# A change to a kernel

A Trainium2 kernel in raw Bass. Each change is traced through the code before it is run; then its result is given, and at the end why.

## The inputs

From the reference program:

~~~python
D_MODEL = 1024
BATCH = 1
SEQ = 256
DEPTH = 1
CTX_LEN = 256
GRID_W = 64
D_MIX = 1024
HEAD_DIM = 64
N_Q_HEADS = 8
N_KV_HEADS = 2
Q_PER_KV = N_Q_HEADS // N_KV_HEADS
D_ATTN = N_Q_HEADS * HEAD_DIM
D_KV = N_KV_HEADS * HEAD_DIM
N_GM_GROUPS = 8
GM_GROUP_DIM = 64
D_GM = N_GM_GROUPS * GM_GROUP_DIM
CHUNK = 128
Q_BLOCK = 128
D_IN = D_ATTN + 2 * D_KV + 2 * D_GM
ROPE_THETA = 10000.0
N_EXPERTS = 16
CAPACITY_FACTOR = 2
EXPERT_FF = 2048
EPS = 1e-6
DEPTH_2 = 2
QBLOCK = 128
WINDOW = 128
MLA_HEADS = D_MODEL // 128
MLA_Q_RANK = D_MODEL // 4
MLA_KV_RANK = D_MODEL // 8
MLA_NOPE = 64
MLA_ROPE = 32
MLA_V = 64
SWA_HEADS = D_MODEL // 128
SWA_KV_HEADS = SWA_HEADS // 4
SWA_HEAD_DIM = 64
FOX_HEADS = D_MODEL // 64
FOX_HEAD_DIM = 64
FOX_WIDTH = FOX_HEADS * FOX_HEAD_DIM
FORGET_BIAS_INIT = 2.0
EVEN_WIDTH = MLA_HEADS * MLA_V + SWA_HEADS * SWA_HEAD_DIM
ODD_SPLITS = (FOX_WIDTH, FOX_WIDTH, FOX_WIDTH, FOX_HEADS, FOX_WIDTH)
N_EVEN = (DEPTH_2 + 1) // 2
def setup_inputs(seed=0):
    out = dict(first_inputs(seed))
    for name, value in second_inputs(seed + 1).items():
        if name != "x":
            out[name + "_2"] = value
    return out
def setup_inputs(seed=0):
    import zlib
    import numpy as np
    out = dict(_drawn_inputs(seed))
    spreads = {}
    factors = {'q_gain': 8.0,
     'k_gain': 8.0,
     'v_gain': 3.978,
     'b_s': 4.162,
     'e_g_in_2': 3.283,
     'e_g_q_a_2': 8.0,
     'e_g_kv_a_2': 5.902,
     'e_sinks_2': 16.164,
     'o_g_in_2': 8.0,
     'o_b_f_2': 8.0}
    for name, (base, spread) in spreads.items():
        noise = np.random.default_rng([zlib.crc32(name.encode()), seed]).standard_normal(out[name].shape)
        drawn = base * np.exp(spread * noise) if base else spread * noise
        out[name] = __import__('jax').numpy.asarray(drawn.astype(out[name].dtype))
    for name, factor in factors.items():
        out[name] = (out[name] * factor).astype(out[name].dtype)
    return out
~~~

## The kernel

This version passes the check below. Parts that the changes do not touch are left out, as marked.

~~~python
from contextlib import ExitStack
import numpy as np
import concourse.bass as bass
from concourse import mybir
F32 = mybir.dt.float32
I32 = mybir.dt.int32
F32R = mybir.dt.float32r
ACT = mybir.ActivationFunctionType
ALU = mybir.AluOpType
AX = mybir.AxisListType
P = 128
D = 1024
T = 256
E = 16
# ... lines 15 to 51 left out
class Blank:
    def __getattr__(self, name):
        return self.take
    def take(self, *args, **kw):
        return self
# ... lines 57 to 62 left out
    def mark(self, *names):
        self.n += 1
        for name in names:
            self.events[name] = (self.sem, self.n)
        return self.sem, 1
    def wait_ge(self, *names):
        for name in names:
            if name is None:
                continue
            sem, value = self.events.get(name, (None, 0)) if isinstance(self.e, Blank) else self.events[name]
            if self.passed.get(id(sem), 0) < value:
                self.passed[id(sem)] = value
                self.e.wait_ge(sem, value)
# ... lines 76 to 79 left out
class Banks:
    def __init__(self):
        self.of, self.was = {}, {}
# ... lines 83 to 85 left out
    def take(self, key, group, hold=False):
        i = self.turn.get(group, 0)
        while group[i % len(group)] in self.held:
            i += 1
        self.turn[group] = i + 1
        b = group[i % len(group)]
        self.of[key] = b
        self.was[key] = ("out", self.tenant[b]) if b in self.tenant else None
        self.tenant[b] = key
        if hold:
            self.held.add(b)
        return b
# ... lines 98 to 102 left out
def body(ctx, nc, A, kin, out):
# ... lines 104 to 109 left out
    banks = Banks()
# ... lines 111 to 113 left out
    PS = ctx.enter_context(nc.psum_tensor("PS", [P, 8, 512], F32))
    def sb(name, *shape, dt=F32):
        return ctx.enter_context(nc.sbuf_tensor(name, [P, *shape], dt))
    KC = sb("KC", S_END)
    ident = KC[:, K_ID:K_ID + 128]
# ... lines 119 to 130 left out
    SG = sb("SG", 2, D)
    vgb = SG[:, 0, 0:512]
    sinkb = KC[:, S_SINK:S_SINK + 8]
    bfb = KC[:, S_BF:S_BF + 16]
    bst = SG[:, 1, 0:512].rearrange("p (m i) -> p m i", m=4)
# ... lines 136 to 169 left out
    ALL6 = (0, 1, 2, 3, 4, 5)
    OB = (6, 7)
# ... lines 172 to 249 left out
    KV = reg(9216, 4, 256)
# ... lines 251 to 257 left out
    kh = KV[:, :, 0:128].rearrange("p t (g d) -> p t g d", g=2)
# ... lines 259 to 273 left out
    mixt = [reg(8704, 4, 128), SG[:, 1, 512:1024].rearrange("p (m i) -> p m i", m=4)]
# ... lines 275 to 291 left out
    SEL = reg(11264, 2, E, 32)
# ... lines 293 to 300 left out
    HB = [reg(4096 + 512 * i, 512) for i in range(2)]
# ... lines 302 to 327 left out
    SGT = SG[:].rearrange("p t (a b) -> p (t a) b", a=4)
# ... lines 329 to 348 left out
    def products(key, h, kk, wc, hc, swap=False):
        wh, wl = [w[:, kk, wc] for w in hilo[key]]
        hh, hl = h[0][:, kk, hc], h[1][:, kk, hc]
        return [(wh, hh), (wl, hh), (wh, hl)] if swap else [(hh, wh), (hh, wl), (hl, wh)]
    def out_of(i):
        return ("out", i)
# ... lines 355 to 376 left out
    def transposes(pe, key, group, pieces, parts=P):
        b = banks.take(key, group)
        pe.wait_ge(banks.was[key])
        for i, in_ in enumerate(pieces):
            t = pe.e.transpose(PS[0:parts, b, 128 * i:128 * i + 128], in_, ident)
        t.then_inc(*pe.mark(key))
    def project(pe, key, ukey, h, tile, width, ks=range(8), o=0, final=False, first=()):
        b = banks.take(key, ALL6)
        pe.wait_ge(banks.was[key])
# ... lines 386 to 390 left out
    def straight(pe, key, ukey, h, n2, final=False, ks=range(8)):
        b = banks.take(key, ALL6)
        pe.wait_ge(banks.was[key])
# ... lines 394 to 401 left out
    def copy_out(lane, key, dst, src, *names):
        if lane.name == "dve":
            lane.e.tensor_copy(dst, src).then_inc(*lane.mark(out_of(key), *names))
        else:
            lane.e.activation(dst, src, ACT.Copy).then_inc(*lane.mark(out_of(key), *names))
# ... lines 407 to 448 left out
    def values_flipped(pe, a, step, n, pt, number, value):
        o = (a, "o", step["bank"])
        if step["first"]:
            b = banks.take(o, (OB[step["bank"] % 2],))
# ... lines 453 to 455 left out
        if step["first"]:
            pe.wait_ge(banks.was[o])
# ... lines 458 to 509 left out
    def turned_out(lane, a, n, r, pt, number):
        lane.wait_ge((a, "t", n, r), pt_free(a, n, r, number))
        copy_out(lane, (a, "t", n, r), pt[(2 * n + r) % number], PS[:, banks.of[a, "t", n, r], :])
    def probabilities_out(lane, n, g):
        lane.wait_ge((1, "t", n, g), (1, "pv", n // 2 - 2) if n >= 4 else None)
        copy_out(lane, (1, "t", n, g), PTB[(n // 2) % 2][:, :, g, 128 * (n % 2):128 * (n % 2) + 128],
# ... lines 516 to 533 left out
    def gate_matmuls(pe, a, halves, h):
        for half in halves:
            ukey = (a, f"g{half}")
            for n2 in range(2):
                key = ("gates", a, half, n2)
                for q in range(4):
                    if q == 0:
                        b = banks.take(key, ALL6, hold=True)
                        pe.wait_ge(banks.was[key])
# ... lines 543 to 602 left out
    def pe_program(pe):
        pe.stage("mix")
        pe.wait_ge(("load", "consts"))
        def mod_part(g, j):
            name, n = MODG[g][j], len(MODG[g])
            key, w = ("mod", g), place[name]
            if j == 0:
                banks.take(key, ALL6 if g != "a" else (OB[1],), hold=True)
                pe.wait_ge(banks.was[key], ("cv", 0), ("cv", 1))
# ... lines 612 to 620 left out
        def mod_cols(g):
            key = ("col", g)
            b = banks.take(key, ALL6)
            pe.wait_ge(banks.was[key], out_of(("mod", g)))
# ... lines 625 to 639 left out
        for k in range(8):
            transposes(pe, ("raw", k), ALL6, [(XN if i < 2 else XC)[:, i % 2, 128 * k:128 * k + 128] for i in range(4)])
# ... lines 642 to 645 left out
        for i in range(4):
            banks.take(("kv", i), ALL6, hold=True)
            pe.wait_ge(banks.was["kv", i])
# ... lines 649 to 662 left out
        transposes(pe, "KT", ALL6, [KR[:, i, :] for i in range(4)])
        pe.wait_ge(("qr", 0), ("qr", 1))
        for i in range(2):
            transposes(pe, ("QT", i), ALL6, [QR[:, i, 128 * n:128 * n + 128] for n in range(4)])
        pe.stage("attention")
        def mixed(i):
            b = banks.take(("mixed", i), ALL6)
            pe.wait_ge(banks.was["mixed", i], ("load", "w_s"), ("vn", 0), ("vn", 1))
# ... lines 671 to 678 left out
        def shifted():
            b = banks.take("shift row", ALL6)
            pe.wait_ge(banks.was["shift row"], "b2")
# ... lines 682 to 684 left out
        def shift_spread():
            b = banks.take("shift", ALL6)
            pe.wait_ge(banks.was["shift"], out_of("shift row"))
# ... lines 688 to 713 left out
        for n in range(9):
            if n < 8:
                i, hn = A1[n]
                for g in range(2):
                    banks.take((1, "s", n, g), ALL6)
                for g in range(2):
                    pe.wait_ge(banks.was[1, "s", n, g])
# ... lines 721 to 725 left out
            if n:
                for g in range(2):
                    pe.wait_ge((1, "p", n - 1, g))
                    transposes(pe, (1, "t", n - 1, g), ALL6,
                               [PB[(2 * (n - 1) + g) % 4][:, 128 * s:128 * s + 128] for s in range(4)])
            turn(side)
            if n and n % 2 == 0:
                batch, i = n // 2 - 1, (n - 1) // 4
                if batch % 2 == 0:
                    banks.take((1, "o", i), (OB[i],))
                    pe.wait_ge(banks.was[1, "o", i])
                pe.wait_ge(out_of(("kv", 3)), *[out_of((1, "t", m_, g)) for m_ in (n - 2, n - 1) for g in range(2)])
                for s in range(4):
                    for g in range(2):
                        m = pe.e.matmul(PS[64 * g:64 * g + 64, OB[i], 256 * (batch % 2):256 * (batch % 2) + 256],
                                        KV[:, s, 128 + 64 * g:192 + 64 * g], PTB[batch % 2][:, s, g, :], start=s == 0,
                                        stop=s == 3)
                m.then_inc(*pe.mark((1, "pv", batch), *([(1, "o", i)] if batch % 2 else [])))
        rest(side)
        out_part(3, True)
        shift_spread()
        pe.stage("router")
        def logits(n2):
            pe.wait_ge(("x1", n2), "wra")
            for k in (2 * n2, 2 * n2 + 1):
                for i in range(2):
                    m = pe.e.matmul(PS[:, OB[i], 0:17], XT[:, k, 128 * i:128 * i + 128], wra[:, k, :], start=k == 0,
                                    stop=False)
        def mean_square(sq, first):
            for k in range(2):
                for i in range(2):
                    m = pe.e.matmul(PS[:, OB[i], 0:17], sq[:, 256 * k + 128 * i:256 * k + 128 * i + 128],
                                    last17, start=False, stop=not first and k == 1)
            if not first:
                m.then_inc(*pe.mark("ms2"))
        def x1_back(h):
            for i in range(2):
                transposes(pe, ("x1t", i, h), ALL6, [XT[:, 4 * h + k, 128 * i:128 * i + 128] for k in range(4)])
        for i in range(2):
            banks.take(("ms2", i), (OB[i],))
        for n2 in range(4):
            out_part(n2, False)
            if n2 == 1:
                pe.wait_ge(banks.was["ms2", 0], banks.was["ms2", 1])
            if n2:
                logits(n2 - 1)
            if n2 == 2:
                x1_back(0)
        pe.wait_ge("sqa")
        mean_square(sqa, True)
        logits(3)
        pe.wait_ge(("sq", 3))
        mean_square(sq2[0], False)
        x1_back(1)
        b = banks.take("g2", ALL6)
        pe.wait_ge(banks.was["g2"])
        for h in range(2):
            pe.wait_ge(out_of(("mod", "g")))
            m = pe.e.matmul(PS[64 * h:64 * h + 64, b, :], quarters[:, 2 * h:2 * h + 1].to_broadcast([P, 64]),
                            bm[:, ROW_OF["g"], :], start=True, stop=True)
        m.then_inc(*pe.mark("g2"))
        b = banks.take("affT", ALL6)
        pe.wait_ge(banks.was["affT"], "aff")
        for i in range(2):
            m = pe.e.transpose(PS[0:16, b, 128 * i:128 * i + 128], aff[:, i, :], ident)
        m.then_inc(*pe.mark("affT"))
        b = banks.take("awake", ALL6)
        pe.wait_ge(banks.was["awake"])
        for n in range(36):
            m = pe.e.transpose(PS[:, b, 128 * (n % 4):128 * (n % 4) + 128], ident, ident)
        m.then_inc(*pe.mark(out_of("awake")))
        b = banks.take("post", ALL6)
        pe.wait_ge(banks.was["post"], "pg")
        for i in range(2):
            m = pe.e.transpose(PS[:, b, 16 * i:16 * i + 16], pg[:, 0, 128 * i:128 * i + 128], ident[0:16, 0:16])
        m.then_inc(*pe.mark("post"))
        pe.wait_ge(*[out_of(("x1t", i, h)) for i in range(2) for h in range(2)])
        def gather(q, group):
            e0, e1 = GROUPS[q]
            w = 32 * (e1 - e0)
            for kh in range(2):
                b = banks.take(("xe", q, kh), group)
                pe.wait_ge(banks.was["xe", q, kh], ("sel", 0) if q == 0 else ("sel", 1))
                for kk in range(4):
                    k = 4 * kh + kk
                    for i in range(2):
# ... lines 812 to 818 stand in the diff
            for k in range(4):
                pe.wait_ge(("load", (name, e_, k)))
                for kk in range(2):
                    for j in range(4):
                        m = pe.e.matmul(PS[32 * j:32 * j + 32, b, :], XE[:, 2 * k + kk, 32 * e_:32 * e_ + 32],
                                        place[name, e_, k][:, kk, 512 * j:512 * j + 512], start=(k == 0 and kk == 0),
                                        stop=(k == 3 and kk == 1))
                m.then_inc(*pe.mark(used((name, e_, k)), *([(name, e_)] if k == 3 else [])))
        def scatter(e_):
            pe.wait_ge(("gt", e_), out_of(("w2", e_)))
            if e_ == 0:
                pe.wait_ge(*[banks.was["acc", i, dh] for i in range(2) for dh in range(2)])
            for i in range(2):
                for dh in range(2):
                    m = pe.e.matmul(PS[:, acc[2 * i + dh], :], GT[e_ % 2][64 * dh:64 * dh + 64, 128 * i:128 * i + 128],
                                    YE[e_ % 2][64 * dh:64 * dh + 64, :], start=(e_ == 0), stop=(e_ == E - 1))
                    if e_ == E - 1:
                        m.then_inc(*pe.mark(("acc", i, dh)))
            if e_ < E - 1:
                m.then_inc(*pe.mark(("scatter", e_)))
        for e_ in range(E):
            if e_ == 5:
                b = banks.take("pos", B4)
                pe.wait_ge(banks.was["pos"], "pflt")
                pe.e.transpose(PS[:, b, 0:2], pflt, ident[0:2, 0:2]).then_inc(*pe.mark("pos"))
            for q, (e0, _) in enumerate(GROUPS):
                if e_ == e0:
                    pe.wait_ge(*[out_of(("xe", q, kh)) for kh in range(2)])
            b1 = banks.take(("w1", e_), B4)
            pe.wait_ge(banks.was["w1", e_])
            up("w1", e_, b1)
            b = banks.take(("row", e_), B4)
            pe.wait_ge(banks.was["row", e_], "pg", "pgg")
            pe.e.matmul(PS[:, b, :], ident[0:16, e_:e_ + 1].to_broadcast([16, 128]), pg.rearrange("p a t -> p (a t)"),
                        start=True, stop=True).then_inc(*pe.mark(("row", e_)))
            b3 = banks.take(("w3", e_), B4)
            pe.wait_ge(banks.was["w3", e_])
            if e_:
                scatter(e_ - 1)
            up("w3", e_, b3)
            pe.wait_ge(("hb", e_))
            transposes(pe, ("ht", e_), B4, [HB[e_ % 2][:, 128 * s:128 * s + 128] for s in range(4)])
            b = banks.take(("w2", e_), B4)
            pe.wait_ge(banks.was["w2", e_], out_of(("ht", e_)))
            for j in range(4):
                pe.wait_ge(("load", ("w2", e_, j)))
                for s in range(4):
                    for dh in range(2):
                        q = 64 * dh + 32 * (s % 2)
                        m = pe.e.matmul(PS[q:q + 32, b, :], HT[e_ % 2][:, 128 * s + 32 * j:128 * s + 32 * j + 32],
                                        place["w2", e_, j][:, s, 512 * dh:512 * dh + 512], start=(j == 0 and s < 2),
                                        stop=(j == 3 and s >= 2))
                m.then_inc(*pe.mark(used(("w2", e_, j)), *([("w2", e_)] if j == 3 else [])))
            if e_ < 4:
                gather(e_ + 1, B4)
        scatter(E - 1)
        for i in range(2):
            for dh in range(2):
                banks.release(("acc", i, dh))
        pe.stage("even")
        pe.wait_ge("xf 0", "xf 1")
        for m_ in range(4):
            transposes(pe, ("HE", m_), ALL6, [XF[:, i, 128 * (2 * m_ + kk):128 * (2 * m_ + kk) + 128]
                                              for kk in range(2) for i in range(2)])
        pe.wait_ge(*[out_of(("HE", m_)) for m_ in range(4)])
        for i in range(2):
            project(pe, ("za", i), ("e", "a"), HE, i, 416, final=i == 1)
        for n2 in range(2):
            straight(pe, ("qst", n2), ("e", "qs"), HE, n2, final=n2 == 1)
        b = banks.take("kst", ALL6)
        pe.wait_ge(banks.was["kst"])
        for k in range(8):
            pe.wait_ge(("split", ("e", "kvs"), k))
            for m_, (l_, r_) in enumerate(products(("e", "kvs"), HE, k, slice(0, 128), slice(0, 256), swap=True)):
                m = pe.e.matmul(PS[:, b, 0:256], l_, r_, start=(k == 0 and m_ == 0), stop=(k == 7 and m_ == 2))
        m.then_inc(*pe.mark("kst"))
        for i in range(2):
            project(pe, ("vs", i), ("e", "kvs"), HE, i, 128, o=128, final=i == 1)
        pe.wait_ge("za norm")
        for kk in range(3):
            transposes(pe, ("ct", kk), ALL6, [ZA[:, i, 128 * kk:128 * kk + 128] for i in range(2)])
        pe.wait_ge(*[out_of(("ct", kk)) for kk in range(3)])
# ... lines 901 to 910 left out
        for src, name in ((QK, "QMT"), (KM, "KMT")):
            pe.wait_ge("qk" if name == "QMT" else "km")
            for hp in range(4):
                transposes(pe, (name, hp), ALL6, [src[:, i, 2 * hp + hh, :] for hh in range(2) for i in range(2)], parts=96)
        for n in range(len(A2) + 1):
            if n < len(A2):
                step, i, nk = A2[n], A2[n]["i"], A2[n]["nk"]
                for r in range(2):
                    banks.take(("e", "s", n, r), ALL6)
                for r in range(2):
                    pe.wait_ge(banks.was["e", "s", n, r])
# ... lines 922 to 936 left out
            if n:
                for r in range(2):
                    pe.wait_ge(("e", "p", n - 1, r))
                    transposes(pe, ("e", "t", n - 1, r), ALL6,
# ... lines 941 to 957 left out
        for m_ in range(4):
            transposes(pe, ("HO", m_), ALL6, [XN4[:, i, 128 * (2 * m_ + kk):128 * (2 * m_ + kk) + 128]
                                              for kk in range(2) for i in range(2)])
# ... lines 961 to 968 left out
        b = banks.take("cumulated", ALL6)
        pe.wait_ge(banks.was["cumulated"], "log f")
# ... lines 971 to 973 left out
        b = banks.take("flT", ALL6)
        pe.wait_ge(banks.was["flT"], out_of("cumulated"))
        for i in range(2):
            m = pe.e.transpose(PS[0:16, b, 128 * i:128 * i + 128], fl[:, i, :], ident)
# ... lines 978 to 987 left out
        for n in range(len(A3) + 1):
            if n < len(A3):
                step, i, nk = A3[n], A3[n]["i"], A3[n]["nk"]
                for r in range(2):
                    banks.take(("o", "s", n, r), ALL6)
                for r in range(2):
                    pe.wait_ge(banks.was["o", "s", n, r])
# ... lines 995 to 1003 left out
            if n:
                for r in range(2):
                    pe.wait_ge(("o", "p", n - 1, r))
                    transposes(pe, ("o", "t", n - 1, r), ALL6,
# ... lines 1008 to 1017 left out
    def by_quarters(pe, key, lr, first):
        b = banks.take((key, "part"), ALL6)
        pe.wait_ge(banks.was[key, "part"], *first)
# ... lines 1021 to 1027 left out
        b2 = banks.take(key, ALL6)
        pe.wait_ge(banks.was[key], out_of((key, "part")))
# ... lines 1030 to 1032 left out
    def dve_program(dve):
# ... lines 1034 to 1044 left out
        for k in range(0, 8, 2):
            dve.wait_ge(("raw", k))
            copy_out(dve, ("raw", k), RAW[:, :, k, :], PS[:, banks.of["raw", k], :].rearrange("p (r t) -> p r t", r=2))
# ... lines 1048 to 1104 left out
        dve.settle(dve.e.tensor_tensor(kh, kh, bc(rsk.rearrange("p (t g) -> p t g", g=2), [P, 4, 2, 64], 3), ALU.mult), "kn")
# ... lines 1106 to 1108 left out
        rope(dve, "kr l", krh[:, 0:2, :, 0:32], krh[:, 0:2, :, 32:64], kh[:, 0:2, :, 0:32], kh[:, 0:2, :, 32:64],
             kt_(0), kt_(1), kt_(2), kt_(3), (rt[:, 0], rt[:, 1]))
        dve.e.tensor_tensor(krh[:, 2:4, :, :], kh[:, 2:4, :, :], bc(kgb, [P, 2, 2, 64], 1, 1),
# ... lines 1112 to 1137 left out
        copy_out(dve, "KT", KT, PS[:, banks.of["KT"], :])
        dve.wait_ge(("QT", 1))
        copy_out(dve, ("QT", 1), QT[:, 1, :], PS[:, banks.of["QT", 1], :])
# ... lines 1141 to 1159 left out
        def beside():
# ... lines 1161 to 1182 left out
            copy_out(dve, "shift row", bbs[0:1, :], PS[0:1, banks.of["shift row"], 0:16])
# ... lines 1184 to 1186 left out
        def outputs_low(i):
            c = slice(128 * i, 128 * i + 128)
            dve.wait_ge(("MT hi", i))
            dve.e.tensor_tensor(MT[1][:, 0:4, c], PS[:, OB[i], :].rearrange("p (n q) -> p n q", n=4),
# ... lines 1191 to 1193 left out
        for n in range(9):
            if n < 8:
                i, hn = A1[n]
                for g in range(2):
                    idx = 8 * i + 4 * g + hn
                    c = slice(idx, idx + 1)
                    dve.wait_ge((1, "s", n, g))
                    dve.settle(dve.e.tensor_reduce(mx1[:, c], PS[:, banks.of[1, "s", n, g], :], AX.X, ALU.max))
                    dve.e.tensor_scalar(nm1[:, c], mx1[:, c], -0.125, None, ALU.mult).then_inc(*dve.mark((1, "nm", n, g)))
            turn(side)
            if n:
                probabilities_out(dve, n - 1, 1)
            if n < 8:
                for g in range(2):
                    idx = 8 * i + 4 * g + hn
                    c = slice(idx, idx + 1)
                    dve.wait_ge((1, "e", n, g))
                    dve.settle(dve.e.reciprocal(sm1[:, c], sm1[:, c]))
                    p = PB[(2 * n + g) % 4]
                    dve.e.tensor_scalar(p, p, sm1[:, c], None, ALU.mult).then_inc(*dve.mark((1, "p", n, g)))
            turn(side)
            if n == 5:
                outputs_low(0)
        rest(side)
        outputs_low(1)
        lo_piece(dve, ("out1", 1), 2)
        dve.stage("router")
        for n2 in range(1, 4):
            x1_add(n2, True)
        dve.wait_ge("shift")
        copy_out(dve, "shift", bbs, PS[:, banks.of["shift"], 0:16])
        for n2 in range(4):
            if n2 in (2, 3):
                dve.wait_ge(("sq", n2 - 1))
                dve.settle(dve.e.tensor_tensor(sqa, sqa, sq2[n2 % 2], ALU.add), ("sqa", n2), *(["sqa"] if n2 == 3 else []))
            x1_add(n2, False)
        dve.wait_ge("ms2")
        dve.e.tensor_scalar(rs2.unsqueeze(2), PS[:, OB[0]:OB[1] + 1, 16:17], EPS, None, ALU.add).then_inc(
            *dve.mark("ms2 eps"))
        dve.wait_ge("rs2", out_of("shift"))
        for i in range(2):
            t = dve.e.scalar_tensor_tensor(out=zl[:, i, :], in0=PS[:, OB[i], 0:16],
                                           scalar=rs2[:, i:i + 1], in1=bbs, op0=ALU.mult, op1=ALU.add)
        dve.settle(t, out_of(("ms2", 0)), out_of(("ms2", 1)))
        dve.settle(dve.e.tensor_reduce(mxr, zl, AX.X, ALU.max))
        dve.e.tensor_scalar(mxr, mxr, -1.0, None, ALU.mult).then_inc(*dve.mark("mxr"))
        dve.wait_ge("exp")
        dve.settle(dve.e.reciprocal(rir, smr))
        dve.e.tensor_tensor(aff, aff, bc(rir, [P, 2, 16], 2), ALU.mult).then_inc(*dve.mark("aff"))
        dve.wait_ge("affT")
        cur = PS[0:16, banks.of["affT"], 0:256]
        for r in range(4):
            dve.settle(dve.e.max(m8, cur))
            dve.settle(dve.e.match_replace(wk[r % 2], m8, cur, -1.0))
            cur = wk[r % 2]
        sel = wk[0]
        dve.settle(dve.e.tensor_scalar(sel, wk[1], -1.0, None, ALU.is_equal))
        dve.settle(dve.e.tensor_tensor_scan(cum, sel, sel, 0.0, ALU.add, ALU.bypass))
        dve.e.tensor_tensor(pg[:, 0, :], cum, sel, ALU.mult).then_inc(*dve.mark("pg"))
        dve.e.tensor_tensor(pg[:, 1, :], PS[0:16, banks.of["affT"], 0:256], sel, ALU.mult).then_inc(
            *dve.mark("pgg", out_of("affT")))
        dve.wait_ge("post")
        dve.settle(dve.e.tensor_copy(post, PS[:, banks.of["post"], 0:32].rearrange("p (t e) -> p t e", t=2)), out_of("post"))
        for i in range(2):
            t = dve.e.tensor_scalar(SEL[:, i, 0, :], iota, post[:, i, 0:1], rs2[:, i:i + 1], ALU.is_equal, ALU.mult)
        t.then_inc(*dve.mark(("sel", 0)))
        for i in range(2):
            t = dve.e.tensor_tensor(SEL[:, i, 1:, :], bc(post[:, i, 1:], [P, E - 1, 32], 2), bc(iota, [P, E - 1, 32], 1),
                                    ALU.is_equal)
        dve.settle(t)
        for i in range(2):
            t = dve.e.tensor_scalar(SEL[:, i, 1:, :], SEL[:, i, 1:, :], rs2[:, i:i + 1], None, ALU.mult)
        t.then_inc(*dve.mark(("sel", 1)))
        def gathered(q):
            e0, e1 = GROUPS[q]
            w = 32 * (e1 - e0)
            dve.wait_ge(("xe", q, 1))
            for kk in range(4):
                k = 4 + kk
# ... lines 1273 to 1278 stand in the diff
        dve.wait_ge("g2", ("load", "gt2_b"))
        dve.e.tensor_tensor(G2, PS[:, banks.of["g2"], :], G2, ALU.add).then_inc(*dve.mark(out_of("g2")))
        for e_ in range(E):
            m = e_ % 2
            if e_ == 5:
                angles(dve)
            dve.wait_ge(("row", e_))
            dve.settle(dve.e.tensor_scalar(EQ[m], PS[:, banks.of["row", e_], 0:256], slotc, None, ALU.is_equal))
            if e_ >= 2:
                dve.wait_ge(("scatter", e_ - 2))
            dve.e.tensor_tensor(GT[m], PS[:, banks.of["row", e_], 256:512], EQ[m], ALU.mult).then_inc(
                *dve.mark(("gt", e_), out_of(("row", e_))))
            dve.wait_ge(("w3", e_), out_of(("w1", e_)))
            dve.e.tensor_tensor(HB[m], PS[:, banks.of["w3", e_], :], HB[m], ALU.mult).then_inc(
                *dve.mark(("hb", e_), out_of(("w3", e_))))
            dve.wait_ge(("w2", e_), out_of("g2"))
            dve.e.tensor_tensor(YE[m], PS[:, banks.of["w2", e_], :], G2, ALU.mult).then_inc(*dve.mark(out_of(("w2", e_))))
            if e_ < 4:
                gathered(e_ + 1)
        dve.stage("even")
        for i in range(2):
            for dh in range(2):
                n, c = 2 * dh + i, slice(512 * dh, 512 * dh + 512)
                dve.wait_ge(("acc", i, dh))
                dve.settle(dve.e.tensor_tensor(X[:, i, c], PS[:, banks.of["acc", i, dh], :], SG[:, i, c], ALU.add),
                           out_of(("acc", i, dh)))
                dve.wait_ge(("load", "g_final"))
                dve.e.tensor_tensor(XN3[:, i, c], X[:, i, c], gfb[:, c], ALU.mult).then_inc(*dve.mark(("y", n)))
        lo_piece(dve, ("e", "a"), 0)
        dve.wait_ge("ra", *[("y", n) for n in range(4)])
        dve.e.tensor_scalar(XF[:, 0, :], XN3[:, 0, :], ra_[:, 0:1], None, ALU.mult).then_inc(*dve.mark("xf 0"))
        for c in list(pieces_of(("e", "a")))[1:]:
            lo_piece(dve, ("e", "a"), c)
        def turned_low(name, lo, hi, a_col):
            for m_ in range(4):
                dve.wait_ge((name, "hi", m_))
                for kk in range(2):
                    k = 2 * m_ + kk
                    t = dve.e.scalar_tensor_tensor(out=lo[:, k, :], in0=PS[:, banks.of[name, m_], 256 * kk:256 * kk + 256],
                                                   scalar=a_col[:, k:k + 1], in1=hi[:, k, :].bitcast(F32), op0=ALU.mult,
                                                   op1=ALU.subtract)
                t.then_inc(*dve.mark(out_of((name, m_))))
        turned_low("HE", HE[1], HE[0], c_ge)
        lo_all(dve, ("e", "qs"))
        for i in range(2):
            dve.wait_ge(("za", i), "xf 0", "xf 1")
            copy_out(dve, ("za", i), ZA[:, i, :], PS[:, banks.of["za", i], 0:416])
        dve.wait_ge("rsa")
        for i in range(2):
            dve.e.tensor_scalar(ZA[:, i, 0:256], ZA[:, i, 0:256], rsa[:, 2 * i:2 * i + 1], None, ALU.mult)
            t = dve.e.tensor_scalar(ZA[:, i, 256:384], ZA[:, i, 256:384], rsa[:, 2 * i + 1:2 * i + 2], None, ALU.mult)
        t.then_inc(*dve.mark("za norm"))
        dve.wait_ge(("qst", 1))
        copy_out(dve, ("qst", 1), QST[:, 2:4, :], PS[:, banks.of["qst", 1], :].rearrange("p (n t) -> p n t", n=2))
        dve.wait_ge("kst", *[out_of(("HE", m_)) for m_ in range(4)], "x 0", "x 1")
        for g in range(2):
            for r in range(2):
                t = dve.e.tensor_copy(KST[64 * r:64 * r + 64, g, :], PS[64 * g:64 * g + 64, banks.of["kst"], 0:256])
        t.then_inc(*dve.mark(out_of("kst")))
        for kk in range(3):
            g_ = c_qa[:, kk:kk + 1] if kk < 2 else c_kva
            dve.wait_ge(("ct hi", kk))
            dve.e.scalar_tensor_tensor(out=CT[1][:, kk, :], in0=PS[:, banks.of["ct", kk], 0:256], scalar=g_,
                                       in1=CT[0][:, kk, :].bitcast(F32), op0=ALU.mult,
                                       op1=ALU.subtract).then_inc(*dve.mark(out_of(("ct", kk))))
        kt2 = [rtmp[:, a, 0:2, :] for a in range(2)]
        dve.wait_ge(("rcs", 0), ("rcs", 1), "za norm")
        rope(dve, "kp", KP[:, :, 0:16], KP[:, :, 16:32], ZA[:, :, 384:400], ZA[:, :, 400:416], cs, sn, sn, cs, kt2)
        before = "kp"
        for i in range(2):
            for o, w, h0, hn in ((0, 480, 0, 5), (480, 288, 5, 3)):
                v = PS[:, banks.of["qup", i, o], 0:w].rearrange("p (h d) -> p h d", d=96)
                tm = [rtmp[:, a, 0:hn, :] for a in range(2)]
                dve.wait_ge(("qk", i, o), before)
                rope(dve, out_of(("qup", i, o)), QK[:, i, h0:h0 + hn, 64:80], QK[:, i, h0:h0 + hn, 80:96], v[:, :, 64:80],
                     v[:, :, 80:96], bc(cs[:, i, :], [P, hn, 16], 1), bc(sn[:, i, :], [P, hn, 16], 1),
                     bc(sn[:, i, :], [P, hn, 16], 1), bc(cs[:, i, :], [P, hn, 16], 1), tm)
                before = out_of(("qup", i, o))
        events["qk"] = events[before]
# ... lines 1358 to 1365 left out
        for dst, name in ((QMT, "QMT"), (KMT, "KMT")):
            for hp in (1, 3):
                dve.wait_ge((name, hp), "qk", out_of(("kvup", 1, 1)), "km")
                copy_out(dve, (name, hp), dst[0:96, 2 * hp:2 * hp + 2, :],
# ... lines 1370 to 1409 left out
        def straight_out(name, dst):
            dve.wait_ge((name, 1))
            copy_out(dve, (name, 1), dst[:, 2:4, :], PS[:, banks.of[name, 1], :].rearrange("p (n t) -> p n t", n=2))
        straight_out("q0", QF[:, 0:4, :])
        dve.wait_ge(("forget", "part"))
        copy_out(dve, ("forget", "part"), part, PS[:, banks.of["forget", "part"], 0:256])
# ... lines 1416 to 1437 left out
        copy_out(dve, "cumulated", fl, PS[:, banks.of["cumulated"], 0:32].rearrange("p (t h) -> p t h", t=2))
# ... lines 1439 to 1447 left out
        for h in range(2):
            dve.wait_ge(("vf", h, 1))
            copy_out(dve, ("vf", h, 1), VF[:, 1, 512 * h:512 * h + 512], PS[:, banks.of["vf", h, 1], :])
# ... lines 1451 to 1506 left out
    def act_program(act):
# ... lines 1508 to 1516 left out
        def mod_row(g, before=None):
            act.wait_ge(("mod", g), before)
            copy_out(act, ("mod", g), bm[:, ROW_OF[g], :], PS[:, banks.of["mod", g], :])
        for k in range(1, 8, 2):
            act.wait_ge(("raw", k))
            copy_out(act, ("raw", k), RAW[:, :, k, :], PS[:, banks.of["raw", k], :].rearrange("p (r t) -> p r t", r=2))
# ... lines 1523 to 1530 left out
        for i in range(4):
            act.wait_ge(("kv", i))
            copy_out(act, ("kv", i), KV[:, i, :], PS[:, banks.of["kv", i], 0:256])
# ... lines 1534 to 1550 left out
        copy_out(act, ("QT", 0), QT[:, 0, :], PS[:, banks.of["QT", 0], :])
        act.stage("attention")
        def mixture_high(n):
            act.wait_ge(("mixg", n))
            act.e.activation(MT[0][:, 4:8, 128 * n:128 * n + 128], mixt[n], ACT.Copy).then_inc(*act.mark(("mixg hi", n)))
        def beside():
            for _ in range(5):
                yield
            for i in range(2):
                mixture_high(i)
                yield
            yield
            for c in (4, 6, 0):
                hi_piece(act, ("out1", 0), c)
                yield
            mod_row("a", ("col", "s0"))
            yield
            hi_piece(act, ("out1", 0), 2)
            yield
            hi_piece(act, ("out1", 1), 4)
            yield
            mod_row("g", ("col", "s1"))
            hi_piece(act, ("out1", 1), 6)
            yield
            yield
            for c in (0, 2):
                hi_piece(act, ("out1", 1), c)
                yield
        def outputs_high(i):
            act.wait_ge((1, "o", i))
            act.e.activation(MT[0][:, 0:4, 128 * i:128 * i + 128], PS[:, OB[i], :].rearrange("p (n q) -> p n q", n=4),
                             ACT.Copy).then_inc(*act.mark(("MT hi", i)))
        side = beside()
        act.wait_ge(out_of(("QT", 0)), out_of(("QT", 1)), out_of("KT"), "kr")
        for n in range(9):
            if n < 8:
                i, hn = A1[n]
                for g in range(2):
                    idx = 8 * i + 4 * g + hn
                    c = slice(idx, idx + 1)
                    act.wait_ge((1, "nm", n, g), p_free(1, n, g))
                    act.e.activation(PB[(2 * n + g) % 4], PS[:, banks.of[1, "s", n, g], :], ACT.Exp, bias=nm1[:, c],
                                     scale=0.125, accum_out=sm1[:, c]).then_inc(
                        *act.mark((1, "e", n, g), out_of((1, "s", n, g))))
            turn(side)
            if n:
                probabilities_out(act, n - 1, 0)
            turn(side)
            if n == 5:
                outputs_high(0)
        outputs_high(1)
        rest(side)
        act.stage("router")
        for n2 in range(4):
            act.wait_ge(("x1", n2), ("sqa", 2) if n2 == 3 else None)
            dst = sqa if n2 == 0 else sq2[(n2 - 1) % 2]
            act.e.activation(dst.rearrange("p (k t) -> p k t", k=2), XT[:, 2 * n2:2 * n2 + 2, :], ACT.Square,
                             scale=float(D) ** -0.5).then_inc(*act.mark(("sq", n2)))
        for i in range(2):
            act.wait_ge(("x1t", i, 0))
            copy_out(act, ("x1t", i, 0), SG[:, i, 0:512], PS[:, banks.of["x1t", i, 0], :])
        act.wait_ge("mxr")
        for i in range(2):
            t = act.e.activation(aff[:, i, :], zl[:, i, :], ACT.Exp, bias=mxr[:, i:i + 1], accum_out=smr[:, i:i + 1])
        t.then_inc(*act.mark("exp"))
        for i in range(2):
            act.wait_ge(("x1t", i, 1))
            copy_out(act, ("x1t", i, 1), SG[:, i, 512:1024], PS[:, banks.of["x1t", i, 1], :])
        def tile_squares(ss_, name, off, mark):
            for i in (1, 0):
                for h in range(2):
                    act.wait_ge(out_of((name, h, i)))
                    act.settle(act.e.activation(reg(off, 512), X[:, i, 512 * h:512 * h + 512], ACT.Square,
                                                scale=float(D) ** -0.5, accum_out=ss_[:, 2 * i + h:2 * i + h + 1]),
                               *([(mark, i)] if h else []))
                yield i
        def gathered(q):
            e0, e1 = GROUPS[q]
            w = 32 * (e1 - e0)
            act.wait_ge(("xe", q, 0))
            for k in range(4):
# ... lines 1632 to 1637 stand in the diff
        for e_ in range(E):
            m = e_ % 2
            if e_ == 5:
                for n in range(2):
                    act.wait_ge(("angle", n))
                    act.e.activation(rcs[:, n, :, :], rcs[:, n, :, :], ACT.Sin).then_inc(*act.mark(("rcs", n)))
            act.wait_ge(("w1", e_), ("ht", e_ - 2) if e_ >= 2 else None)
            act.e.activation(HB[m], PS[:, banks.of["w1", e_], :], ACT.Silu).then_inc(*act.mark(out_of(("w1", e_))))
            act.wait_ge(("ht", e_), ("w2", e_ - 2) if e_ >= 2 else None)
            copy_out(act, ("ht", e_), HT[m], PS[:, banks.of["ht", e_], :])
            if e_ < 4:
                gathered(e_ + 1)
        act.stage("even")
        for i in range(2):
            for dh in range(2):
                n, c = 2 * dh + i, slice(512 * dh, 512 * dh + 512)
                act.wait_ge(out_of(("acc", i, dh)))
                act.settle(act.e.activation(reg(0, 512), X[:, i, c], ACT.Square, scale=float(D) ** -0.5,
                                            accum_out=ssx[:, n:n + 1]), *(["ssx"] if n == 3 else []))
                act.wait_ge(("y", n))
                act.settle(act.e.activation(reg(0, 512), XN3[:, i, c], ACT.Square, scale=float(D) ** -0.5,
                                            accum_out=ssy[:, n:n + 1]), *(["ssy"] if n == 3 else []))
        hi_piece(act, ("e", "a"), 0)
        act.wait_ge("ra")
        act.e.activation(XF[:, 1, :], XN3[:, 1, :], ACT.Copy, scale=ra_[:, 1:2]).then_inc(*act.mark("xf 1"))
        for c in list(pieces_of(("e", "a")))[1:]:
            hi_piece(act, ("e", "a"), c)
        def turned_high(name, hi, a_col):
            for m_ in range(4):
                act.wait_ge((name, m_))
                for kk in range(2):
                    k = 2 * m_ + kk
                    t = act.e.activation(hi[:, k, :], PS[:, banks.of[name, m_], 256 * kk:256 * kk + 256], ACT.Identity,
                                         bias=0.0, scale=a_col[:, k:k + 1])
                t.then_inc(*act.mark((name, "hi", m_)))
        turned_high("HE", HE[0], c_ge)
        hi_all(act, ("e", "qs"))
        act.wait_ge("xf 0", "xf 1")
        for i in range(2):
            act.wait_ge(out_of(("za", i)))
            act.settle(act.e.activation(jk, ZA[:, i, 0:256], ACT.Square, scale=1.0 / 16, accum_out=ssa[:, 2 * i:2 * i + 1]))
            act.settle(act.e.activation(jk[:, 0:128], ZA[:, i, 256:384], ACT.Square, scale=128.0 ** -0.5,
                                        accum_out=ssa[:, 2 * i + 1:2 * i + 2]), *(["ssa"] if i else []))
        hi_all(act, ("e", "kvs"))
        act.wait_ge(("qst", 0))
        copy_out(act, ("qst", 0), QST[:, 0:2, :], PS[:, banks.of["qst", 0], :].rearrange("p (n t) -> p n t", n=2))
        hi_all(act, ("qup",))
        hi_all(act, ("kvup",))
        for i in range(2):
            act.wait_ge(("vs", i), ("rcs", 0), ("rcs", 1))
            copy_out(act, ("vs", i), VS[:, i, :], PS[:, banks.of["vs", i], 0:128])
        for kk in range(3):
            g_ = c_qa[:, kk:kk + 1] if kk < 2 else c_kva
            act.wait_ge(("ct", kk))
            act.e.activation(CT[0][:, kk, :], PS[:, banks.of["ct", kk], 0:256], ACT.Identity, bias=0.0,
                             scale=g_).then_inc(*act.mark(("ct hi", kk)))
        hi_all(act, ("e", "g1"))
        act.wait_ge("x 0", "x 1")
        for i in range(2):
            for o, w, h0, hn in ((0, 480, 0, 5), (480, 288, 5, 3)):
                v = PS[:, banks.of["qup", i, o], 0:w].rearrange("p (h d) -> p h d", d=96)
                act.wait_ge(("qup", i, o))
                act.e.activation(QK[:, i, h0:h0 + hn, 0:64], v[:, :, 0:64], ACT.Copy).then_inc(*act.mark(("qk", i, o)))
        for i in range(2):
            for o in range(2):
                v = PS[:, banks.of["kvup", i, o], :].rearrange("p (h d) -> p h d", d=128)
                act.wait_ge(("kvup", i, o))
                act.e.activation(KM[:, i, 4 * o:4 * o + 4, 0:64], v[:, :, 0:64], ACT.Copy)
                act.e.activation(VM[:, i, 4 * o:4 * o + 4, :], v[:, :, 64:128], ACT.Copy).then_inc(
                    *act.mark(out_of(("kvup", i, o))))
        hi_all(act, ("e", "g0"))
        side = gate_act(act, "e", (1, 0), ["x 0", "x 1"], (("out2", 0), ("out2", 1)))
        for _ in range(4):
            turn(side)
        for dst, name in ((QMT, "QMT"), (KMT, "KMT")):
            for hp in (0, 2):
                act.wait_ge((name, hp), "qk", out_of(("kvup", 1, 1)), "km")
                copy_out(act, (name, hp), dst[0:96, 2 * hp:2 * hp + 2, :],
                         PS[0:96, banks.of[name, hp], :].rearrange("p (h t) -> p h t", h=2))
# ... lines 1717 to 1740 left out
        def straight_out(name, dst):
            act.wait_ge((name, 0))
            copy_out(act, (name, 0), dst[:, 0:2, :], PS[:, banks.of[name, 0], :].rearrange("p (n t) -> p n t", n=2))
# ... lines 1744 to 1755 left out
        for h in range(2):
            act.wait_ge(("vf", h, 0))
            copy_out(act, ("vf", h, 0), VF[:, 0, 512 * h:512 * h + 512], PS[:, banks.of["vf", h, 0], :])
# ... lines 1759 to 1777 left out
    def pool_program(pool):
# ... lines 1779 to 1803 left out
        pool.wait_ge(out_of(("xe", 4, 0)), out_of(("xe", 4, 1)))
# ... lines 1805 to 1871 left out
def tiled(inputs):
    def rows(w):
# ... lines 1874 to 1876 left out
    out = {"t_mod": np.stack([flat(rows(inputs["w_mod"][0])[:, :, MOD_AT[n] + 512 * h:MOD_AT[n] + 512 * h + 512])
                              for n, h in MODS])}
    for n, o, w in [("kv", 512, 256), ("q", 0, 512), ("vv", 1280, 512), ("u", 768, 512)]:
        out["t_in_" + n] = flat(rows(inputs["w_in"][0])[:, :, o:o + w])
# ... lines 1881 to 1884 left out
    for n, o, w in [("a", 0, 416), ("qs", 416, 512), ("kvs", 928, 256), ("g1", 1696, 512), ("g0", 1184, 512)]:
        out["t_e_" + n] = flat(rows(inputs["e_w_in_2"][0])[:, :, o:o + w])
    out["t_qup"] = flat(rows(inputs["e_w_q_up_2"][0]))
    out["t_kvup"] = flat(rows(inputs["e_w_kv_up_2"][0]))
    for n, o in [("q0", 0), ("q1", 512), ("k0", 1024), ("k1", 1536), ("v0", 2048), ("v1", 2560), ("g0", 3088), ("g1", 3600)]:
        out["t_o_" + n] = flat(rows(inputs["o_w_in_2"][0])[:, :, o:o + 512])
    for h in range(2):
        for t, n in (("out1", "w_out"), ("out2", "e_w_out_2"), ("out3", "o_w_out_2")):
            a = rows(inputs[n][0])[:, :, 512 * h:512 * h + 512]
# ... lines 1894 to 1937 left out
~~~

## The check

Each version is built for the chip and then run in the instruction-level simulator with its race detector on. The run must end, and the outputs must be finite and agree with the reference within bounds. A version can fail by a data race, a semaphore race, a deadlock, NaN or inf, wrong values, a read of memory that it has not written, or a refusal by the build. The simulator fills memory that was never written with NaN and refuses most reads of bytes that still belong to an earlier tile.

## Change 1, to the kernel above

~~~diff
--- before.py
+++ after.py
@@ -812,7 +812,19 @@
                         m = pe.e.matmul(PS[:, b, w * kk:w * kk + w], SG[:, i, 128 * k:128 * k + 128],
                                         SEL[:, i, e0:e1, :].rearrange("p e s -> p (e s)"), start=(i == 0), stop=(i == 1))
                 m.then_inc(*pe.mark(("xe", q, kh)))
-        gather(0, ALL6)
+        for kh in range(2):
+            b = banks.take(("rows 0", kh), ALL6)
+            pe.wait_ge(banks.was["rows 0", kh], ("sel", 0))
+            for i in range(2):
+                m = pe.e.matmul(PS[0:32, b, :], SEL[:, i, 0, :], SG[:, i, 512 * kh:512 * kh + 512], start=(i == 0),
+                                stop=(i == 1))
+            m.then_inc(*pe.mark(("rows 0", kh)))
+        for kh in range(2):
+            b = banks.take(("xe", 0, kh), OB)
+            pe.wait_ge(banks.was["xe", 0, kh], out_of(("rows 0", kh)))
+            for kk in range(4):
+                m = pe.e.transpose(PS[:, b, 32 * kk:32 * kk + 32], HB[kh][0:32, 128 * kk:128 * kk + 128], ident[0:32, 0:32])
+            m.then_inc(*pe.mark(("xe", 0, kh)))
         pe.stage("experts")
         acc = [banks.take(("acc", i, dh), (4 + 2 * i + dh,), hold=True) for i in range(2) for dh in range(2)]
         def up(name, e_, b):
@@ -1273,6 +1285,8 @@
                 t = dve.e.tensor_scalar(XE[:, k, 32 * e0:32 * e1], PS[:, banks.of["xe", q, 1], w * kk:w * kk + w],
                                         ab[:, 4, k:k + 1], ab[:, 5, k:k + 1], ALU.mult, ALU.add)
             t.then_inc(*dve.mark(out_of(("xe", q, 1))))
+        dve.wait_ge(("rows 0", 1))
+        copy_out(dve, ("rows 0", 1), HB[1][0:32], PS[0:32, banks.of["rows 0", 1], :])
         gathered(0)
         dve.stage("experts")
         dve.wait_ge(out_of(("xe", 0, 0)), out_of(("xe", 0, 1)))
@@ -1632,6 +1646,8 @@
                 t = act.e.activation(XE[:, k, 32 * e0:32 * e1], PS[:, banks.of["xe", q, 0], w * k:w * k + w], ACT.Identity,
                                      bias=ab[:, 5, k:k + 1], scale=ab[:, 4, k:k + 1])
             t.then_inc(*act.mark(out_of(("xe", q, 0))))
+        act.wait_ge(("rows 0", 0))
+        copy_out(act, ("rows 0", 0), HB[0][0:32], PS[0:32, banks.of["rows 0", 0], :])
         gathered(0)
         act.stage("experts")
         act.wait_ge(out_of(("xe", 0, 0)), out_of(("xe", 0, 1)))
~~~

### Trace

1. The diff, hunk by hunk.
 - PE: `gather(0, ALL6)` goes. In its place come two `("rows 0", kh)` groups from ALL6, writing `PS[0:32, b, :]`, and two `("xe", 0, kh)` groups from OB (banks 6, 7), built by four transposes each from `HB[kh][0:32]`.
 - DVE: waits for `("rows 0", 1)`, copies it into `HB[1][0:32]`, then runs `gathered(0)`.
 - ACT: waits for `("rows 0", 0)`, copies it into `HB[0][0:32]`, then runs `gathered(0)`.

2. Algebra of the rows. `matmul(out, lhsT, rhs)` is lhsT.T @ rhs. `SEL[:, i, 0, :]` is [128, 32] and `SG[:, i, 512*kh:512*kh+512]` is [128, 512], so the output is [32 slots, 512 features], one full 2 KiB bank wide. i=0 starts and i=1 stops. For kh=0 the features are 0..511, for kh=1 512..1023. The removed gather computed features by slots from the same two operands. The factor `rs2` is still inside SEL. The rows matmul is the transpose of the former result.

3. Does the transpose restore the layout that `gathered(0)` reads? For kh=0, kk=0, `HB[0][0:32, 0:128]` goes to `PS[:, 6, 0:32]`; kh=0, kk=3 fills columns 96..127. For kh=1, kk=2, HB[1] columns 256..383 are features 768..895, which is k=6, at columns 64..95. ACT reads `w * k`, DVE reads `w * kk` with k = 4 + kk. This needs w = 32, so `GROUPS[0]` must be one expert. GROUPS is left out. However, the old gather for q=0 waited only for `("sel", 0)`, which covers expert 0 alone, and the expert loop calls for groups 1..4 after experts 0..3. Had group 0 been wider, the old code would have read `SEL[:, i, 1:]` unwritten. Width 32 follows.

4. Operand rules. The input has 32 partitions, the identity is `ident[0:32, 0:32]`, the output is 128 by 32 fp32. Everything starts at partition 0. DVE and ACT both read PSUM and write SBUF with 32 partitions and 512 columns on each side. HB already feeds an fp32-identity transpose in the expert loop. Each rows output is 512 fp32, exactly the one-bank limit of the Trainium skill's PSUM page. No operand is illegal.

5. Accumulation bits. The four transposes into bank 6 touch disjoint columns and none accumulates afterwards, so clearing the zero region loses no sum. In a rows bank only one group is open, quadrant 0.

6. Bank rotation. ALL6 handed out two banks for the old gather; it hands out two for rows, so later ALL6 positions are unchanged. The sequence g2, affT, awake, post, rows 0, rows 1 uses six successive turns, distinct unless a held bank is skipped; `was` waits cover whichever tenant is met. The key OB = (6, 7) has its own turn counter. The earlier visible takes use one-element groups `(OB[i],)`. With no hold left on either bank, a first use at turn 0 gives 6 and then 7. A hold on 7 from mod "a" must already be gone, since `(1, "o", 1)` took the group (7,) and would have looped otherwise. Even another turn value gives the two banks in turn, each guarded.

7. Is bank 6 or 7 still being read? Their tenants are `("ms2", 0)` and `("ms2", 1)`. `pe.wait_ge(banks.was["xe", 0, kh], ...)` waits for `out_of(("ms2", i))`, signalled after the `zl` instructions, the last reads of those banks. The `ms2 eps` read comes earlier on DVE. Closed by that wait.

8. The accumulators take 4, 5, 6, 7 after this. For 6 and 7, `was` is now `out_of(("xe", 0, kh))`. `scatter(0)` waits for all four `was` entries before its first matmul, and both `gathered(0)` bodies mark these names. Where banks 4 or 5 belonged to rows, `out_of(("rows 0", kh))` is marked by `copy_out`. B4 takers of a rows bank meet the same mark. No bank is rewritten under a reader.

9. Deadlock. PE: wait sel 0, rows 0, rows 1, wait ACT's copy, xe 0 0, wait DVE's copy, xe 0 1. ACT: the wait for `("rows 0", 0)` stands after the x1t copies, which PE awaits before rows. DVE: after sel 1, which needs nothing newer from PE than `post`. Each engine then waits for xe. The chain has no cycle. The names are new but marked before the stage change on each side, in the same stage style as `xe`.

10. Read after write through HB. PE reads HB[0] after `out_of(("rows 0", 0))`, on ACT's completed copy, and HB[1] after DVE's. The bytes read, partitions 0..31 and 512 columns, are exactly those copied.

11. Later writes of HB. ACT's Silu for e=0 waits for `("w1", 0)`, marked by PE matmuls after the transposes; the Trainium skill's TensorE page has matmuls start and complete in program order. For e=1, `("w1", 1)` does the same for HB[1] and also follows DVE's copy through PE. Both reuses are ordered.

12. Earlier tenants of the HB range, offsets 4096..5119. The first HB write used to come after `out_of(("xe", 0, 1))`; now ACT may write HB[0] once sel 0 and rows 0 are done, while DVE is still on sel 1. Which reads are then open? PE's reads of XT, MT, weights, sq, aff and pg precede rows on its queue. DVE's reads of zl, cum, wk and aff precede the sel 0 mark. ACT's own reads for the squares and of zl are closed by its wait for `("rows 0", 0)` before its copy, since PE waits for `("sq", 3)` and, after DVE's wait for `exp`, for `aff` before rows. Open on DVE are the reads of `post`, `iota`, `rs2` and SEL. SEL is 11264..12287, clear of HB. The small tiles' placements are left out, as are Pool's work and the DMA starts in this period. G2, pg and expert weight places live alongside HB in the expert loop and cannot share its bytes.

13. SEL itself: PE reads `SEL[:, i, 0, :]` while DVE writes `SEL[:, i, 1:, :]`. Per partition expert 0 occupies 32 elements and the writes start after them; the bytes are disjoint. SG reads follow `pe.wait_ge(*[out_of(("x1t", i, h)) ...])`, which remains in front.

14. Values: one fp32 selection product per slot and a transpose carrying it across. Slots that an expert fills are finite; HB partitions 32..127 stay unread.

15. Weighing. No printed line gives a fault. The riskiest new access is the early ACT write to HB[0] over unseen former tenants; the large printed ones close through PE order and `("sel", 0)`, leaving only small-tile placement and Pool or DMA activity open. The other new reuse, banks 6 and 7, is closed by `banks.was["xe", 0, kh]`. The forecast is a pass.

Verdict before the run: it passes the check (chance of passing: 82 in 100).

### Result

The version passed the check. It also gave the right result on a Trainium2 chip.

## Why change 1 passed

A near version deadlocked:

~~~text
DeadlockException: Deadlock detected!
simulate(): machine quiescent with 13 timeline(s) still parked — deadlock:
  Core 0: PE waits for DVE, DVE waits for PE.
  Core 0: PE is stuck at I-1485 (EventSemaphore, just before kernel.py:826): s_dve_experts (Sem117) is 0 and must be >= 1. DVE I-5776 (TensorTensor, kernel.py:1294) would add 1, but comes 5 instructions after I-5769, where DVE is stuck; 86 more instructions would add to it.
  Core 0: DVE is stuck at I-5769 (TensorScalarPtr, kernel.py:1285): s_pe_router (Sem110) is 15 and must be >= 17. PE I-1489 (Matmult, kernel.py:826) would add 1, but comes 4 instructions after I-1485, where PE is stuck; 1 more instruction would add to it.
  C
~~~

From that version to this one:

~~~diff
--- before.py
+++ after.py
@@ -821,5 +821,5 @@
             m.then_inc(*pe.mark(("rows 0", kh)))
         for kh in range(2):
-            b = banks.take(("xe", 0, kh), ALL6)
+            b = banks.take(("xe", 0, kh), OB)
             pe.wait_ge(banks.was["xe", 0, kh], out_of(("rows 0", kh)))
             for kk in range(4):
~~~

The easiest break is a deadlock over a PSUM bank. PE fills `("xe", 0, kh)` before DVE leaves `gathered(0)`, yet DVE marks `out_of("g2")` only after it, with `dve.e.tensor_tensor(G2, ...)`. So the xe banks must not wait for g2.

`take` rotates ALL6. From g2 on come g2, affT, awake, post and the two rows groups: six turns. With ALL6 the seventh, `("xe", 0, 0)`, meets g2's bank, and its `was` is `out_of("g2")`. The near version's message fits. PE is stuck at I-1485, wanting `s_dve_experts` at 1, which TensorTensor I-5776 (likely the G2 add) would give. DVE is stuck at I-5769, wanting `s_pe_router` at 17 with 15 reached: both xe marks are missing. PE I-1489, four instructions on, is likely the last of the four transposes of `("xe", 0, 0)`.

`b = banks.take(("xe", 0, kh), OB)` puts xe on banks 6 and 7, whose tenants are the ms2 pair. DVE marks their outs in the `zl` step, long before. In the earlier kernel `gather(0, ALL6)` took only turns five and six, so it never reached g2.

The deciding rule, that a new tenant waits for the old one's out, comes from the code; the message confirms the cycle.

The trace in hindsight. Step 7 decided it: banks 6 and 7 wait only on the ms2 outs, marked earlier. Step 6 counted the six turns but did not say that a seventh meets g2, and step 9 says "The chain has no cycle" without placing the G2 add after `gathered(0)`; both conclusions hold here. Step 12 is false in "PE's reads of XT, MT, weights, sq, aff and pg precede rows on its queue": each `("row", e_)` matmul reads `pg` later, and the experts' weights are read later too; its next lines cover these. Step 12 also rested on left-out placements and Pool work, and step 3 inferred GROUPS. The pass and the correct chip result settle those doubts for this version.

To carry over. When a change adds takes to a rotating PSUM bank group, count the turns to see whose bank each new take meets, and check that the old tenant's out mark does not stand behind a wait on the new take's own result.
